# A change to a kernel

A Trainium2 kernel in raw Bass for eight cores. Each change is traced through the code before it is run; then its result is given, and at the end why.

## The inputs

From the reference program:

~~~python
D_MODEL = 1024
BATCH = 1
SEQ = 512
DEPTH = 2
N_EVEN = (DEPTH + 1) // 2
N_ODD = DEPTH // 2
D_FF = 2816
MIX_WIDTH = D_MODEL
ATTN_WIDTH = MIX_WIDTH // 2
DIFF_HEADS = 4
DIFF_HEAD_DIM = ATTN_WIDTH // (2 * DIFF_HEADS)
DIFF_V_DIM = 2 * DIFF_HEAD_DIM
POOL_WIDTH = MIX_WIDTH - ATTN_WIDTH
POOL_GROUPS = 4
POOL_GROUP_DIM = POOL_WIDTH // POOL_GROUPS
POOL_WINDOWS = (2, 4, 8, 16)
EVEN_IN = 3 * ATTN_WIDTH + POOL_WIDTH
CONV_WIDTH = 3
CONV_DIM = D_MODEL
Q_BLOCK = 128
EPS = 1e-6
kernel_name = "hybrid_diffattn_pool_shortconv_macaron"
_drawn_inputs = setup_inputs
def setup_inputs(seed: int = 0) -> dict:
    key = jax.random.key(seed)
    ks = iter(jax.random.split(key, 32))
    f32 = jnp.float32
    def nrm(shape, fan_in):
        return jax.random.normal(next(ks), shape, f32) * (fan_in ** -0.5)
    def gain(shape):
        return jnp.ones(shape, f32) + 0.05 * jax.random.normal(next(ks), shape, f32)
    return {
        "x": jax.random.normal(next(ks), (BATCH, SEQ, D_MODEL), f32),
        "ffn1_norm": gain((DEPTH, D_MODEL)),
        "ffn1_w_gate": nrm((DEPTH, D_MODEL, D_FF), D_MODEL),
        "ffn1_w_up": nrm((DEPTH, D_MODEL, D_FF), D_MODEL),
        "ffn1_w_down": nrm((DEPTH, D_FF, D_MODEL), D_FF),
        "ffn2_norm": gain((DEPTH, D_MODEL)),
        "ffn2_w_gate": nrm((DEPTH, D_MODEL, D_FF), D_MODEL),
        "ffn2_w_up": nrm((DEPTH, D_MODEL, D_FF), D_MODEL),
        "ffn2_w_down": nrm((DEPTH, D_FF, D_MODEL), D_FF),
        "mix_norm": gain((DEPTH, D_MODEL)),
        "even_w_in": nrm((N_EVEN, D_MODEL, EVEN_IN), D_MODEL),
        "even_w_out": nrm((N_EVEN, MIX_WIDTH, D_MODEL), MIX_WIDTH),
        "q_gain": gain((N_EVEN, DIFF_HEAD_DIM)),
        "k_gain": gain((N_EVEN, DIFF_HEAD_DIM)),
        "subln_gain": gain((N_EVEN, DIFF_V_DIM)),
        "lambda_q1": 0.1 * jax.random.normal(next(ks), (N_EVEN, DIFF_HEAD_DIM), f32),
        "lambda_k1": 0.1 * jax.random.normal(next(ks), (N_EVEN, DIFF_HEAD_DIM), f32),
        "lambda_q2": 0.1 * jax.random.normal(next(ks), (N_EVEN, DIFF_HEAD_DIM), f32),
        "lambda_k2": 0.1 * jax.random.normal(next(ks), (N_EVEN, DIFF_HEAD_DIM), f32),
        "w_pool": nrm((N_EVEN, POOL_GROUPS, POOL_GROUP_DIM, POOL_GROUP_DIM), POOL_GROUP_DIM),
        "pool_scale": gain((N_EVEN, POOL_WIDTH)),
        "odd_w_in": nrm((N_ODD, D_MODEL, 3 * CONV_DIM), D_MODEL),
        "conv_w": nrm((N_ODD, CONV_WIDTH, CONV_DIM), CONV_WIDTH),
        "odd_w_out": nrm((N_ODD, CONV_DIM, D_MODEL), CONV_DIM),
    }
def setup_inputs(seed=0):
    import zlib
    import numpy as np
    out = dict(_drawn_inputs(seed))
    spreads = {}
    factors = {'lambda_k2': 3.644}
    for name, (base, spread) in spreads.items():
        noise = np.random.default_rng([zlib.crc32(name.encode()), seed]).standard_normal(out[name].shape)
        drawn = base * np.exp(spread * noise) if base else spread * noise
        out[name] = __import__('jax').numpy.asarray(drawn.astype(out[name].dtype))
    for name, factor in factors.items():
        out[name] = (out[name] * factor).astype(out[name].dtype)
    return out
~~~

## The kernel

This version passes the check below. Parts that the changes do not touch are left out, as marked.

~~~python
from contextlib import ExitStack
import numpy as np
from concourse import mybir
F32 = mybir.dt.float32
F32R = mybir.dt.float32r
ALU = mybir.AluOpType
ACT = mybir.ActivationFunctionType
AX_X = mybir.AxisListType.X
CORES = 8
P = 128
D = 1024
T = 512
FF = 2816
NB = D // P
TB = T // P
FT = FF // P
GROUPS = (4, 3, 3, 3, 3, 3, 3)
HEADS = 4
HD = 64
WINDOWS = (2, 4, 8, 16)
CONV = 3
EPS = 1e-6
X_BLOCKS = (0, 1, 2, 4, 6, 8)
LAM_INIT = 0.8 - 0.6
MASKED = -1e30
OWN = T // CORES
ROWS = OWN + CONV - 1
POOL_ROWS = ROWS + max(WINDOWS) - 1
UNIT = 8 * P
CHUNK = 512
HALVES = D // CHUNK
HALF_NB = NB // 2
CHUNKS = [(c, min(CHUNK, FF - c)) for c in range(0, FF, CHUNK)]
RAW = 20
GX_SLOTS = 8
X_SLOTS = 2
EXTRA = GX_SLOTS + X_SLOTS
SPLIT = 4
MORE_SPLIT = 3
LAG = 2
LEAD = 3
PAIR_LEAD = 5
LAST_LEAD = 7
FFN_UNITS = 3 * D * FF // (P * UNIT)
U_GU = [3 * sum(GROUPS[:q]) for q in range(len(GROUPS))]
U_DOWN = [u + 2 * tiles for u, tiles in zip(U_GU, GROUPS)]
U_K = FFN_UNITS
U_Q = U_K + 4
U_V = U_Q + 4
U_U = U_V + 4
U_EVEN_OUT = U_U + 4
U_FFN = [U_EVEN_OUT + 8, U_EVEN_OUT + 8 + FFN_UNITS]
U_ODD = U_FFN[1] + FFN_UNITS
U_ODD_OUT = U_ODD + 24
U_FFN.append(U_ODD_OUT + 8)
ODD_ORDER = (("c", 0), ("h", 0), ("c", 1), ("h", 1), ("b", 0), ("b", 1))
ODD_END = {which: U_ODD + 4 * (i + 1) for i, which in enumerate(ODD_ORDER)}
ODD_END["c", 0] += 2
UNITS = U_FFN[2] + FFN_UNITS
FFN_GU = 2 * NB * FF // UNIT
FFN_DOWN = FFN_UNITS - FFN_GU
FIRST_EXTRA = U_U + RAW
BEFORE_X = 10
FIRST_MORE = U_EVEN_OUT + 4
MORE_OVER_H = 2
WHOLE = {U_EVEN_OUT, U_EVEN_OUT + 1, U_FFN[0], U_FFN[0] + 4}
WHOLE |= {U_ODD + u for u in (9, 14)} | {U_ODD_OUT + u for u in (1, 5)}
WHOLE |= {U_FFN[2] + u for u in (1, 3, 4, 9, 17, 25, 33)}
N_NORMS = 6
COL_CONV = N_NORMS * NB
COL_PSCALE = COL_CONV + CONV * NB
COL_QGAIN = COL_PSCALE + HEADS
COL_KGAIN, COL_SUB, N_COLS = COL_QGAIN + 1, COL_QGAIN + 2, COL_QGAIN + 3
# ... lines 74 to 80 stand in the diff
KV_BANK, Q_BANK, STAT_BANK, U_BANK = 0, 4, 5, 7
X_OWN_BANK = 6
KT_BANKS = (6, 7)
QT_BANK = 4
SCORE_BANK = 4
POOL_BANK = 7
WT_BANKS = (6, 6, 3, 3)
O_BANKS, OT_BANKS = (0, 2), (1, 3)
EVEN_OUT = ((0, 4), (0, 6), (1, 4), (0, 0), (1, 0), (0, 2), (1, 6), (1, 2))
PAIR_HEADS = 2
TURN_BANKS = (4, 5)
RES_BANKS = (6, 7)
ODD_BANKS = ((0, 1, 2), (6, 7, 3))
ZT_BANK, BT_BANK = 4, 5
FACTOR_BANK = 3
def tile_bank(t):
    return (*GATE_BANKS, DOWN_BANKS[0])[t] if t <= FIRST_TILES else GATE_BANKS[(t - FIRST_TILES - 1) % 2]
def tile_end(t, u, kinds):
    return u + kinds if t >= FIRST_TILES else len(FIRST_KS)
def down_order(tiles):
    early = range(len(DOWN_BANKS))
    return ([(m, k) for m in early for k in range(tiles - 1)] + [(m, tiles - 1) for m in early]
            + [(m, k) for m in range(len(DOWN_BANKS), NB) for k in range(tiles)])
def stream_plan():
    units = []
    def tile(name, layer, col):
        units.append([(name, layer, k, col, P) for k in range(NB)])
    def rows(name, layer, k, nk, col, width=CHUNK):
        units.append([(name, layer, k + j, col, width) for j in range(nk)])
    def chunk(name, layer, col, width=CHUNK, ks=(0, NB)):
        nk = UNIT // width
        for k in range(ks[0], ks[1], nk):
            rows(name, layer, k, nk, col, width)
    def ffn(which, layer):
        gate, up, down = (f"{which}_w_{kind}" for kind in ("gate", "up", "down"))
        for ks in ((0, HALF_NB), (HALF_NB, NB)):
            chunk(gate, layer, 0, CHUNK, ks)
            chunk(up, layer, 0, CHUNK, ks)
        for col, width in CHUNKS[1:]:
            chunk(gate, layer, col, width)
            chunk(up, layer, col, width)
        for n in range(HALVES):
            chunk(down, layer, n * CHUNK, CHUNK, (0, FT))
    def out_projection(name, order):
        for ks in order:
            for n in range(HALVES):
                chunk(name, 0, n * CHUNK, CHUNK, ks)
    for q, n in enumerate(GROUPS):
        first = sum(GROUPS[:q])
        if q == 0:
            for ks in FIRST_KS:
                units.append([(f"ffn1_w_{kind}", 0, k, t * P, P)
                              for k in ks for t in range(FIRST_TILES) for kind in ("gate", "up")])
        for t in range(max(first, FIRST_TILES), first + n):
            for kind in ("gate", "up"):
                tile(f"ffn1_w_{kind}", 0, t * P)
        tiles = [("ffn1_w_down", 0, first + k, m * P, P) for m, k in down_order(n)]
        for i in range(0, len(tiles), UNIT // P):
            units.append(tiles[i:i + UNIT // P])
    for col in (1, 0, 2, 3):
        chunk("even_w_in", 0, col * CHUNK)
    for n, k in EVEN_OUT:
        rows("even_w_out", 0, k, 2, n * CHUNK)
    ffn("ffn2", 0)
    ffn("ffn1", 1)
    for which, half in ODD_ORDER:
        col = "bch".index(which) * D + half * CHUNK
        if (which, half) == ("c", 0):
            for ks in ((0, HALF_NB), (HALF_NB, NB)):
                chunk("odd_w_in", 0, col, CHUNK, ks)
                chunk("odd_w_in", 0, col + D, CHUNK, ks)
        elif (which, half) != ("h", 0):
            chunk("odd_w_in", 0, col)
    out_projection("odd_w_out", ((0, HALF_NB), (HALF_NB, NB)))
    ffn("ffn2", 1)
    return units
def raw_slots():
    slots, uses, before = [], [], []
    last, count = {}, {}
    oldest = [u % RAW for u in sorted(range(FIRST_EXTRA, FIRST_EXTRA + RAW), key=lambda u: u + 3 * (u - RAW in WHOLE))]
    ring = []
    for i in range(GX_SLOTS // 2):
        ring += [RAW + 2 * i, RAW + 2 * i + 1, oldest[i]]
    ring += oldest[GX_SLOTS // 2:BEFORE_X] + [RAW + GX_SLOTS + i for i in range(X_SLOTS)] + oldest[BEFORE_X:]
    for u in range(UNITS):
        slot = u % RAW if u < FIRST_EXTRA else ring[(u - FIRST_EXTRA) % len(ring)]
        slots.append(slot)
        uses.append(count.get(slot, 0))
        before.append(last.get(slot))
        count[slot] = count.get(slot, 0) + 1
        last[slot] = u
    return slots, uses, before
def split_slots():
    slots, before, counts, last = [], [], [], {}
    count, first = 0, None
    for u in range(UNITS):
        if u in WHOLE:
            slots.append(None)
            before.append(None)
        else:
            if u < FIRST_MORE:
                slot = count % SPLIT
            else:
                first = count if first is None else first
                at = (count - first) % (SPLIT + MORE_SPLIT)
                slot = SPLIT + MORE_SPLIT - 1 - at if at < MORE_SPLIT else (first + at - MORE_SPLIT) % SPLIT
            slots.append(slot)
            before.append(last.get(slot))
            last[slot] = u
            count += 1
        counts.append(count)
    return slots, before, counts
def build(nc, x_in, stream, params, w_pool, lambdas, mask_in, windows_in, ident_in, pairs_in, halo_in, out):
    raw_slot, raw_use, slot_before = raw_slots()
    split_slot, split_before, split_count = split_slots()
    with ExitStack() as ctx:
        def sb(name, shape, dt=F32):
            return ctx.enter_context(nc.sbuf_tensor(name, shape, dt))
        def sem(name):
            return ctx.enter_context(nc.semaphore(name))
        with ExitStack() as later:
            def second_part(name, shape, dt=F32):
                return later.enter_context(nc.sbuf_tensor(name, shape, dt))
            raw_more = second_part("raw_more", [P, EXTRA, UNIT])
            split_more = second_part("split_more", [P, MORE_SPLIT, 2, UNIT], F32R)
        gx = sb("gx", [P, NB, 2, T], F32R)
        with ExitStack() as over_x:
            values = over_x.enter_context(nc.sbuf_tensor("values", [P, TB, T], F32))
            probs = over_x.enter_context(nc.sbuf_tensor("probs", [ROWS, 2, 2, T], F32))
        x = sb("x", [P, NB, T])
        with ExitStack() as over_h:
            def attention(name, shape):
                return over_h.enter_context(nc.sbuf_tensor(name, shape, F32))
            qk_tok = attention("qk_tok", [P, TB + 1, T])
            qk_square = attention("qk_square", [P, 2, T])
            qT = attention("qT", [P, HEADS, ROWS])
        h = sb("h", [P, GROUPS[0], 2, T], F32R)
        raw = sb("raw", [P, RAW, UNIT])
        whi = sb("whi", [P, SPLIT, UNIT], F32R)
        wlo = sb("wlo", [P, SPLIT, UNIT], F32R)
        with nc.sbuf_tensor("hs", [P, FT, 2, ROWS], F32R) as hs:
            pass
        with nc.sbuf_tensor("hs_pairs", [P, FT, 2, OWN], F32R) as hs_pairs:
            pass
        with nc.sbuf_tensor("kT", [P, HEADS, T], F32) as kT:
            pass
# ... lines 227 to 232 stand in the diff
            pass
        with nc.sbuf_tensor("wT", [P, HEADS, TB, ROWS], F32) as wT:
            pass
        gs = sb("gs", [P, NB, 2, ROWS], F32R)
        with nc.sbuf_tensor("pool_w", [P, HEADS, P], F32) as pool_w:
            pass
        ys = sb("ys", [P, NB, 2, ROWS], F32R)
        g32 = sb("g32", [P, NB, ROWS])
        x_tok = sb("x_tok", [ROWS, D])
        with ExitStack() as over_tok:
            over_tok.enter_context(nc.sbuf_tensor("other_tok", [P, 3, CHUNK], F32))
            gx_own = over_tok.enter_context(nc.sbuf_tensor("gx_own", [P, NB, 2, POOL_ROWS], F32R))
        act_tok = sb("act_tok", [P, 2, CHUNK])
        hid_tok = sb("hid_tok", [P, 2, CHUNK])
        square_tok = sb("square_tok", [P, 2, CHUNK])
        u_tok = hid_tok[0:POOL_ROWS, 0, :]
        mask = act_tok[0:ROWS, 0, :]
        windows = act_tok[0:POOL_ROWS, 1, 0:HEADS * ROWS].rearrange("p (a n) -> p a n", n=ROWS)
        pairs = sb("pairs", [P, OWN])
        repeat = sb("repeat", [OWN, P])
        ident = sb("ident", [P, P])
        ones = sb("ones", [P, P])
        halo = sb("halo", [P, 1])
        cols = sb("cols", [P, N_COLS])
        ms4, Rc = (sb(n, [P, TB]) for n in ("ms4", "Rc"))
        qk_ss, qk_ms, qk_rs = (sb(n, [P, TB + 1, 2 * HEADS]) for n in ("qk_ss", "qk_ms", "qk_rs"))
        o_ss, o_ms, o_rs = (sb(n, [ROWS, HEADS]) for n in ("o_ss", "o_ms", "o_rs"))
        ss, ms1, R2 = (sb(n, [ROWS, w]) for n, w in (("ss", 2), ("ms1", 1), ("R2", 1)))
        R2_pairs = sb("R2_pairs", [P, 1])
        warm = sb("warm", [P, 1])
        minus_half = sb("minus_half", [P, 2 * HEADS])
        mx, nbias, sums, rec = (sb(n, [ROWS, 2, 2]) for n in ("mx", "nbias", "sums", "rec"))
        lam_rows = sb("lam_rows", [ROWS, 4, HD])
        lam_prod = sb("lam_prod", [ROWS, 2, HD])
        lam_sum = sb("lam_sum", [ROWS, 2])
        lam_exp = sb("lam_exp", [ROWS, 2])
        lam_pair = sb("lam_pair", [ROWS, 2])
        sub_gain = sb("sub_gain", [P, 1])
        zb = sb("zb", [P, HALVES, HALF_NB, ROWS])
        ps = ctx.enter_context(nc.psum_tensor("ps", [P, 8, T], F32))
        raw_in = [sem(f"raw_in{i}") for i in range(RAW + EXTRA)]
        x_in_done = [sem(f"x_in{i}") for i in range(len(X_BLOCKS) - 1)]
        first_half, hi_first, lo_first = (sem(n) for n in ("first_half", "hi_first", "lo_first"))
        cols_in, consts_in, stored = (sem(n) for n in ("cols_in", "consts_in", "stored"))
        (consts, hi_done, lo_done, w_used, xhi_done, sq_done, acc_zero, sq_added, gx_ready,
         norm_spread, norm_ms, norm_root, norm_diagonal, norm_ps, norm_ready, gate_scaled, up_scaled,
         silu_done, h_new, hhi_done,
         h_ready, down_ps, x_new, gx_own_ready, kv_ps) = (sem(n) for n in (
             "consts hi_done lo_done w_used xhi_done sq_done acc_zero sq_added gx_ready "
             "norm_spread norm_ms norm_root norm_diagonal norm_ps norm_ready gate_scaled up_scaled "
             "silu_done h_new hhi_done "
             "h_ready down_ps x_new gx_own_ready kv_ps").split())
        (lam_sum_ready, lam_exp_ready, norm_stats, rc_ms, rc_ready, qk_squared, qk_summed, qk_factors,
         qk_normed, x_own_ps, x_own_ready, u_taken, kT_ps, kT_ready, qT_ps, qT_ready, v_ready,
         scores_ready, bias_ready, exp_done, probs_ready, wT_ps, wT_ready, o_ps, o_squared, o_summed, o_factors,
         o_normed, oT_ps, y_hi, y_ready, pooled_ps, pooled_ready, pool_ps, pool_scaled, pool_hi,
         pool_ready) = (sem(n) for n in (
             "lam_sum_ready lam_exp_ready norm_stats rc_ms rc_ready qk_squared qk_summed qk_factors "
             "qk_normed x_own_ps x_own_ready u_taken kT_ps kT_ready qT_ps qT_ready v_ready "
             "scores_ready bias_ready exp_done probs_ready wT_ps wT_ready o_ps o_squared o_summed o_factors "
             "o_normed oT_ps y_hi y_ready pooled_ps pooled_ready pool_ps pool_scaled pool_hi "
             "pool_ready").split())
        (tok_new, tok_squared, tok_norm, xT_ps, g32_new, ghi_done, gs_ready, tok_silu,
         hid_new, hidT_ps, hs_hi, hs_ready, c_taken, z_new, b_taken, zT_ps, bT_ps, z_taken, conv_new, conv_hi,
         conv_ready, factor_ps, factor_ready, pair_gate, pair_up, pair_ps, pair_silu, pair_new, pair_hi,
         pair_ready, pair_low, step, pool_step) = (sem(n) for n in (
             "tok_new tok_squared tok_norm xT_ps g32_new ghi_done gs_ready tok_silu "
             "hid_new hidT_ps hs_hi hs_ready c_taken z_new b_taken zT_ps bT_ps z_taken conv_new conv_hi "
             "conv_ready factor_ps factor_ready pair_gate pair_up pair_ps pair_silu pair_new pair_hi "
             "pair_ready pair_low step pool_step").split())
        def raw_unit(u):
            slot = raw_slot[u]
            return raw[:, slot, :] if slot < RAW else raw_more[:, slot - RAW, :]
        def split_unit(u):
            slot = split_slot[u]
            if slot < SPLIT:
                return whi[:, slot, :], wlo[:, slot, :]
            return split_more[:, slot - SPLIT, 0, :], split_more[:, slot - SPLIT, 1, :]
        def splittable(u, used):
            return u < UNITS and (split_before[u] is None or split_before[u] < used)
        def down_last(q, m):
            i = down_order(GROUPS[q]).index((m, GROUPS[q] - 1))
            return U_DOWN[q] + i // (UNIT // P), i % (UNIT // P) == UNIT // P - 1
        def down_count(q, m):
            blocks = [(g, b) for g in range(q + 1) for b in range(NB) if g < q or b <= m]
            return sum(not down_last(g, b)[1] for g, b in blocks)
        def hidden_count(f, c):
            return len(CHUNKS) * f + c + 1
        def up_end(f, c):
            return U_FFN[f] + sum(2 * NB * width // UNIT for _, width in CHUNKS[:c + 1])
        def gate_end(f, c):
            return up_end(f, c) - (NB * CHUNKS[c][1] // UNIT if c else HALF_NB * CHUNK // UNIT)
        def turn_end(s, n):
            if s in (0, 3):
                return (U_EVEN_OUT, U_ODD_OUT)[s // 3] + 6 + 2 * n
# ... lines 328 to 333 stand in the diff
        @block.sync
        def _(sp):
            def load(u):
                if slot_before[u] in WHOLE:
                    sp.wait_ge(w_used, slot_before[u] + 1)
                elif slot_before[u] is not None:
                    sp.wait_ge(lo_done, split_count[slot_before[u]])
                elif RAW <= raw_slot[u] < RAW + GX_SLOTS:
                    sp.wait_ge(w_used, U_V + (raw_slot[u] - RAW) // 2 + 1)
                elif raw_slot[u] == RAW + GX_SLOTS:
                    sp.wait_ge(o_ps, HEADS)
                sp.dma_start(raw_unit(u), stream[u]).then_inc(raw_in[raw_slot[u]], 16)
            def x_blocks(i):
                own = slice(X_BLOCKS[i], X_BLOCKS[i + 1])
                sp.dma_start(x[:, own, :], x_in[:, own, :]).then_inc(x_in_done[i], 16)
            sp.dma_start(raw_unit(0)[:, 0:CHUNK], stream[0, :, 0:CHUNK]).then_inc(first_half, 16)
            sp.dma_start(raw_unit(0)[:, CHUNK:], stream[0, :, CHUNK:]).then_inc(raw_in[raw_slot[0]], 16)
            x_blocks(1)
            for u in range(1, len(FIRST_KS)):
                load(u)
                x_blocks(u + 1)
            for dst, src in ((lam_rows[:, :, :], lambdas), (ident[:, :], ident_in), (mask, mask_in),
                             (windows, windows_in), (pool_w[:, :, :], w_pool), (halo[:, :], halo_in),
# ... lines 357 to 362 stand in the diff
                sp.dma_start(out[:, n * CHUNK:(n + 1) * CHUNK],
                             x_tok[0:OWN, n * CHUNK:(n + 1) * CHUNK]).then_inc(stored, 16)
            sp.wait_ge(stored, 16 * HALVES)
        N_CONSTS = 8 * 16
        @block.gpsimd
# ... lines 368 to 374 stand in the diff
                    pool.tensor_tensor(Rc[:, :], ms4[:, :], minus_half[:, 0:TB], ALU.pow).then_inc(norm_root, 1)
                pool.memset(acc[:, :], 0.0).then_inc(acc_zero, 1)
                pool.wait_ge(acc_zero, r + 1)
                for m in range(NB):
                    pool.wait_ge(sq_done, NB * r + m + 1)
                    pool.tensor_tensor(acc[:, :], acc[:, :], squares[:, m % 2, :],
                                       ALU.add).then_inc(sq_added, 1)
                    pool.wait_ge(sq_added, NB * r + m + 1)
            steps = [0]
            def then(instruction):
                steps[0] += 1
                instruction.then_inc(pool_step, 1)
                pool.wait_ge(pool_step, steps[0])
            def inverse_root(r, mean, total, count, power):
                then(pool.tensor_scalar(mean, total, 1.0 / count, EPS, ALU.mult, ALU.add))
                return pool.tensor_tensor(r, mean, power, ALU.pow)
            pool.wait_ge(rc_ms, 1)
            pool.tensor_tensor(Rc[:, :], ms4[:, :], minus_half[:, 0:TB], ALU.pow).then_inc(rc_ready, 1)
            for i in range(TB + 1):
                rows = P if i < TB else ROWS
                pool.wait_ge(qk_summed, i + 1)
                inverse_root(qk_rs[0:rows, i, :], qk_ms[0:rows, i, :], qk_ss[0:rows, i, :], HD,
                             minus_half[0:rows, :]).then_inc(qk_factors, 1)
            for i in range(HEADS // PAIR_HEADS):
                own = slice(i * PAIR_HEADS, (i + 1) * PAIR_HEADS)
                pool.wait_ge(o_summed, i + 1)
                inverse_root(o_rs[:, own], o_ms[:, own], o_ss[:, own], P,
                             minus_half[0:ROWS, 0:PAIR_HEADS]).then_inc(o_factors, 1)
            for s in range(len(TURN_NORM)):
                pool.wait_ge(tok_squared, 2 * s + 2)
                then(pool.tensor_tensor(ms1[:, :], ss[:, 0:1], ss[:, 1:2], ALU.add))
                inverse_root(R2[:, :], ms1[:, :], ms1[:, :], D, minus_half[0:ROWS, 0:1]).then_inc(tok_norm, 1)
        @block.tensor
        def _(pe):
            def wait_unit(u):
                if u in WHOLE:
                    pe.wait_ge(raw_in[raw_slot[u]], 16 * (raw_use[u] + 1))
                else:
                    pe.wait_ge(lo_done, split_count[u])
            def whole_product(dst, k, rows, u, i, width, begin, end):
                return pe.matmul(dst, g32[:, k, 0:rows], raw_unit(u)[:, i * width:(i + 1) * width], start=begin, stop=end)
            def tile_product(dst, u, i, moving_hi, moving_lo, begin, end):
                hi, lo = (w[:, i * P:(i + 1) * P] for w in split_unit(u))
                pe.matmul(dst, hi, moving_hi, start=begin, stop=False)
                pe.matmul(dst, hi, moving_lo, start=False, stop=False)
                return pe.matmul(dst, lo, moving_hi, start=False, stop=end)
            def row_product(dst, tokens_hi, tokens_lo, u, i, width, begin, end):
                hi, lo = (w[:, i * width:(i + 1) * width] for w in split_unit(u))
                pe.matmul(dst, tokens_hi, hi, start=begin, stop=False)
                pe.matmul(dst, tokens_hi, lo, start=False, stop=False)
                return pe.matmul(dst, tokens_lo, hi, start=False, stop=end)
            def pair_units(bank, tokens, u, ks, n_k, width=CHUNK):
                per_unit = UNIT // width
                dst = ps[:, bank, 0:width]
                for j, k in enumerate(range(*ks)):
                    if j % per_unit == 0:
                        wait_unit(u)
                    if u in WHOLE:
                        done = whole_product(ps[0:OWN, bank, 0:width], k, OWN, u, j % per_unit, width, False, False)
                    else:
                        hi, lo = (w[:, j % per_unit * width:(j % per_unit + 1) * width] for w in split_unit(u))
                        both = tokens[:, k, :, :].rearrange("p a n -> p (a n)")
                        pe.matmul(dst, both, hi, start=k == 0, stop=False)
                        done = pe.matmul(dst, both, lo, start=False, stop=k == n_k - 1)
                    if j % per_unit == per_unit - 1:
                        done.then_inc(w_used, 1)
                        u += 1
                return u
            def row_units(bank, tokens, u, ks, n_k, width=CHUNK, rows=ROWS, first_k=0, last_k=None):
                per_unit = UNIT // width
                last_k = n_k - 1 if last_k is None else last_k
                for j, k in enumerate(range(*ks)):
                    if j % per_unit == 0:
                        wait_unit(u)
                    dst, begin, end = ps[0:rows, bank, 0:width], k == first_k, k == last_k
                    if u in WHOLE:
                        done = whole_product(dst, k, rows, u, j % per_unit, width, begin, end)
                    else:
                        done = row_product(dst, tokens[:, k, 0, 0:rows], tokens[:, k, 1, 0:rows], u, j % per_unit,
                                           width, begin, end)
                    if j % per_unit == per_unit - 1:
                        done.then_inc(w_used, 1)
                        u += 1
                return u
            def square_sums(bank, signal):
                for tb in range(TB):
                    done = pe.matmul(ps[:, bank, tb:tb + 1], acc[:, tb * P:(tb + 1) * P], ones[:, 0:1],
                                     start=True, stop=True)
                done.then_inc(signal, 1)
            def first_tiles():
                banks = [tile_bank(t) + kind for t in range(FIRST_TILES) for kind in range(2)]
                hi, lo = split_unit(0)
                pe.wait_ge(hi_first, 1)
                pe.wait_ge(xhi_done, 1)
                for i, bank in enumerate(banks):
                    pe.matmul(ps[:, bank, :], hi[:, i * P:(i + 1) * P], gx[:, 0, 0, :], start=True, stop=False)
                pe.wait_ge(gx_ready, 1)
                for i, bank in enumerate(banks):
                    pe.matmul(ps[:, bank, :], hi[:, i * P:(i + 1) * P], gx[:, 0, 1, :], start=False, stop=False)
                pe.wait_ge(lo_first, 1)
                for i, bank in enumerate(banks):
                    pe.matmul(ps[:, bank, :], lo[:, i * P:(i + 1) * P], gx[:, 0, 0, :], start=False, stop=False)
                for u, ks in enumerate(FIRST_KS):
                    if u == len(FIRST_KS) - 1:
                        pe.wait_ge(sq_added, NB)
                        square_sums(SPREAD_BANK, norm_spread)
                    wait_unit(u)
                    for k in ks[u == 0:]:
                        pe.wait_ge(gx_ready, k + 1)
                        for i, bank in enumerate(banks):
                            done = tile_product(ps[:, bank, :], u, k % 2 * len(banks) + i,
                                                gx[:, k, 0, :], gx[:, k, 1, :], False, k == NB - 1)
                    done.then_inc(w_used, 1)
                pe.wait_ge(norm_diagonal, 1)
                pe.matmul(ps[:, SPREAD_BANK, :], ones[:, :], gbuf[:, :], start=True, stop=True).then_inc(norm_ps, 1)
            def gate_up(t, u):
                if t > FIRST_TILES:
                    pe.wait_ge(up_scaled, t - 1 if t > FIRST_TILES + 2 else t - FIRST_TILES)
                for kind in range(2):
                    wait_unit(u + kind)
                    for k in range(NB):
                        done = tile_product(ps[:, tile_bank(t) + kind, :], u + kind, k,
                                            gx[:, k, 0, :], gx[:, k, 1, :], k == 0, k == NB - 1)
                    done.then_inc(w_used, 1)
            def down(q, u0):
                tiles, per_unit = GROUPS[q], UNIT // P
                if q == 0:
                    pe.wait_ge(up_scaled, FIRST_TILES + 1)
                for i, (m, k) in enumerate(down_order(tiles)):
                    tile = NB * q + m
                    if k == 0 and tile >= len(DOWN_BANKS):
                        pe.wait_ge(x_new, tile - len(DOWN_BANKS) + 1)
                    if i % per_unit == 0:
                        wait_unit(u0 + i // per_unit)
                    if m == 0:
                        pe.wait_ge(h_ready, sum(GROUPS[:q]) + k + 1)
                    done = tile_product(ps[:, DOWN_BANKS[tile % len(DOWN_BANKS)], :], u0 + i // per_unit, i % per_unit,
                                        h[:, k, 0, :], h[:, k, 1, :], k == 0, k == tiles - 1)
                    if i % per_unit == per_unit - 1:
# ... lines 514 to 522 stand in the diff
                    if q or t >= FIRST_TILES:
                        gate_up(sum(GROUPS[:q]) + t, U_GU[q] + 2 * t)
                down(q, U_DOWN[q])
            def all_tokens(u0, j):
                wait_unit(u0 + j)
                ks = (2 * j, 2 * j + 1)
                if j < NB // 2 - 1:
                    order = [(k, tb) for k in ks for tb in range(TB)]
                else:
                    order = [(k, tb) for tb in range(TB) for k in ks]
                pe.wait_ge(gx_ready, NB + ks[1] + 1)
                for k, tb in order:
                    own = slice(tb * P, (tb + 1) * P)
                    done = row_product(ps[:, KV_BANK + tb, :], gx[:, k, 0, own], gx[:, k, 1, own],
                                       u0 + j, k - ks[0], CHUNK, k == 0, k == NB - 1)
                    if k == NB - 1 and tb < TB - 1:
                        done.then_inc(kv_ps, 1)
                done.then_inc(w_used, 1)
            pe.wait_ge(up_scaled, FT)
            for j in range(4):
                if j == 2:
                    pe.wait_ge(x_new, len(GROUPS) * NB)
                    pe.wait_ge(sq_added, 2 * NB)
                    square_sums(STAT_BANK, norm_stats)
                all_tokens(U_K, j)
            row_units(Q_BANK, gx, U_Q, (0, NB), NB)
            pe.wait_ge(consts_in, N_CONSTS)
            for m in range(NB):
                done = pe.transpose(ps[0:ROWS, X_OWN_BANK + m // HALF_NB, m % HALF_NB * P:(m % HALF_NB + 1) * P],
                                    x[:, m, 0:ROWS], ident[:, :])
            done.then_inc(x_own_ps, 1)
            pe.wait_ge(gx_own_ready, 1)
            pe.wait_ge(qk_squared, TB)
            all_tokens(U_V, 0)
            def scores(hd):
                if hd:
                    pe.wait_ge(exp_done, hd)
                for c in range(2):
                    part = slice(c * HD, (c + 1) * HD)
                    done = pe.matmul(ps[0:ROWS, SCORE_BANK + c, :], qT[part, hd, :], kT[part, hd, :],
                                     start=True, stop=True)
                done.then_inc(scores_ready, 1)
            def transpose_weights(hd):
                pe.wait_ge(probs_ready, hd + 1)
                if hd:
                    pe.wait_ge(wT_ready, hd)
                for kb in range(TB):
                    done = pe.transpose(ps[:, WT_BANKS[hd], kb * ROWS:(kb + 1) * ROWS],
                                        probs[:, hd % 2, 0, kb * P:(kb + 1) * P], ident[0:ROWS, 0:ROWS])
                done.then_inc(wT_ps, 1)
            def weigh_values(hd):
                pe.wait_ge(wT_ready, hd + 1)
                for kb in range(TB):
                    done = pe.matmul(ps[0:ROWS, O_BANKS[hd // PAIR_HEADS], hd * P:(hd + 1) * P], wT[:, hd, kb, :],
                                     values[:, kb, hd * P:(hd + 1) * P], start=kb == 0, stop=kb == TB - 1)
                done.then_inc(o_ps, 1)
            pe.wait_ge(x_own_ready, 2)
            for tb in range(TB):
                pe.wait_ge(qk_normed, tb + 1)
                if tb >= 2:
                    pe.wait_ge(kT_ready, tb - 1)
                for hd in range(HEADS):
                    done = pe.transpose(ps[:, KT_BANKS[tb % 2], hd * P:(hd + 1) * P],
                                        qk_tok[:, tb, hd * P:(hd + 1) * P], ident[:, :])
                done.then_inc(kT_ps, 1)
            pe.wait_ge(qk_normed, TB + 1)
            for hd in range(HEADS):
                done = pe.transpose(ps[:, QT_BANK, hd * ROWS:(hd + 1) * ROWS],
                                    qk_tok[0:ROWS, TB, hd * P:(hd + 1) * P], ident[0:ROWS, 0:ROWS])
            done.then_inc(qT_ps, 1)
            all_tokens(U_V, 1)
            pe.wait_ge(kT_ready, TB)
            pe.wait_ge(qT_ready, 1)
            pe.wait_ge(rc_ms, 1)
            scores(0)
            all_tokens(U_V, 2)
            scores(1)
            transpose_weights(0)
            all_tokens(U_V, 3)
            scores(2)
# ... lines 603 to 759 left out
        def _(act):
            rounded = [0]
            def ahead(used, before=UNITS):
                while rounded[0] < before and splittable(rounded[0], used):
# ... lines 764 to 768 left out
                    if split_before[u] is not None:
                        act.wait_ge(w_used, split_before[u] + 1)
# ... lines 771 to 783 left out
            act.wait_ge(consts, 1)
            act.activation(warm[:, :], ones[:, 0:1], ACT.Silu)
# ... lines 786 to 838 left out
            act.wait_ge(w_used, U_Q)
# ... lines 840 to 842 left out
            act.wait_ge(w_used, U_V)
# ... lines 844 to 891 left out
            for tb in range(TB):
                if tb < TB - 1:
                    act.wait_ge(kv_ps, TB - 1 + tb + 1)
                else:
                    act.wait_ge(w_used, U_U)
# ... lines 897 to 901 left out
            act.wait_ge(w_used, U_U + 4)
# ... lines 903 to 945 left out
            def ffn(f, s):
                for c, (_, width) in enumerate(CHUNKS):
                    ahead(gate_end(f, c) - LAG)
                    act.wait_ge(w_used, gate_end(f, c))
# ... lines 950 to 961 left out
            def last_ffn():
# ... lines 963 to 974 left out
                for c, (_, width) in enumerate(CHUNKS):
                    for kind, (end, dst, taken) in enumerate(((gate_end(2, c), act_tok, pair_gate),
# ... lines 977 to 982 left out
                        act.wait_ge(w_used, end)
# ... lines 984 to 996 left out
                for n in range(HALVES):
                    end = turn_end(4, n)
                    ahead(end - LAG)
                    act.wait_ge(w_used, end)
# ... lines 1001 to 1011 left out
            def take_c(half, end):
                ahead(end - LAG)
                act.wait_ge(w_used, end)
# ... lines 1015 to 1017 left out
            def take_b(half, end):
                ahead(end - LAG)
                act.wait_ge(w_used, end)
# ... lines 1021 to 1043 left out
        def _(dve):
# ... lines 1045 to 1086 left out
            dve.tensor_scalar(ms4[:, :], ps[:, SPREAD_BANK, 0:TB], 1.0 / D, EPS, ALU.mult,
# ... lines 1088 to 1094 left out
            dve.tensor_copy(R[:, :], ps[:, SPREAD_BANK, :]).then_inc(norm_ready, 1)
            dve.wait_ge(norm_ready, 1)
            def hidden(t, slot, u):
                bank = tile_bank(t)
                ahead(tile_end(t, u, 1) - LAG)
                dve.wait_ge(w_used, tile_end(t, u, 1))
                dve.tensor_tensor(gbuf[:, :], ps[:, bank, :], R[:, :], ALU.mult).then_inc(gate_scaled, 1)
                ahead(tile_end(t, u, 2) - LAG)
                dve.wait_ge(w_used, tile_end(t, u, 2))
# ... lines 1104 to 1113 left out
            for q, tiles in enumerate(GROUPS):
                for t in range(tiles):
                    hidden(sum(GROUPS[:q]) + t, t, U_GU[q] + 2 * t)
                for m in range(NB):
                    unit, ends = down_last(q, m)
                    ahead(unit + 1 - LAG)
                    if ends:
                        dve.wait_ge(w_used, unit + 1)
# ... lines 1122 to 1226 left out
            def residual(s, n, coefficient):
                lead(turn_end(s, n))
                dve.wait_ge(w_used, turn_end(s, n))
# ... lines 1230 to 1259 left out
            def ffn(f, s):
                dve.wait_ge(tok_norm, s + 1)
                for c, (_, width) in enumerate(CHUNKS):
# ... lines 1263 to 1267 left out
                    dve.wait_ge(w_used, up_end(f, c))
# ... lines 1269 to 1277 left out
            def last_ffn():
# ... lines 1279 to 1300 left out
                for n in range(HALVES):
                    half = slice(n * CHUNK, (n + 1) * CHUNK)
                    dve.wait_ge(w_used, turn_end(4, n))
# ... lines 1304 to 1313 left out
            def gate_h(half, end):
                lead(end)
                dve.wait_ge(w_used, end)
# ... lines 1317 to 1366 left out
        for name, layer, k, col, width in blocks:
# ... lines 1368 to 1385 left out
    for core in range(CORES):
# ... lines 1387 to 1414 left out
~~~

## The check

Each version is built for the chip and then run in the instruction-level simulator with its race detector on. The run must end, and the outputs must be finite and agree with the reference within bounds. A version can fail by a data race, a semaphore race, a deadlock, NaN or inf, wrong values, a read of memory that it has not written, or a refusal by the build. The simulator fills memory that was never written with NaN and refuses most reads of bytes that still belong to an earlier tile.

## Change 1, to the kernel above

~~~diff
--- before.py
+++ after.py
@@ -74,7 +74,8 @@
 TURN_NORM = (2, 3, 4, 5)
 FIRST_TILES = 2
 FIRST_KS = ((0, 1), (2, 3), (4, 5), (6, 7))
-WARM = 14
+WARM = 12
+PACED_FROM = 8
 GATE_BANKS = (0, 2)
 DOWN_BANKS = (4, 5, 6, 7)
 SPREAD_BANK = 7
@@ -227,6 +228,8 @@
         R = sb("R", [P, T])
         acc = sb("acc", [P, T])
         gbuf = sb("gbuf", [P, T])
+        with nc.sbuf_tensor("warm_ones", [P, 2 * P], F32R) as warm_ones:
+            pass
         ubuf = sb("ubuf", [P, T])
         squares = sb("squares", [P, 2, T])
         with nc.sbuf_tensor("gs_pairs", [P, NB, 2, OWN], F32R) as gs_pairs:
@@ -328,6 +331,8 @@
             return U_FFN[{1: 0, 2: 1, 4: 2}[s]] + FFN_GU + (n + 1) * FFN_DOWN // HALVES
         def xT(n):
             return ps[:, TURN_BANKS[n], 0:HALF_NB * ROWS].rearrange("p (k n) -> p k n", n=ROWS)
+        def paced_after(u):
+            return (2 * (u - PACED_FROM) + 2) // 3 + 2 if u >= PACED_FROM else 0
         def spread(columns, width):
             return columns.unsqueeze(2).to_broadcast([P, columns.shape[1], width])
         block = ctx.enter_context(nc.Block())
@@ -357,6 +362,8 @@
                              (pairs[:, :], pairs_in[:, 0:OWN]), (repeat[:, :], pairs_in[0:OWN, OWN:])):
                 sp.dma_start(dst, src).then_inc(consts_in, 16)
             for u in range(4, UNITS):
+                if u < RAW and paced_after(u) > 0:
+                    sp.wait_ge(w_used, paced_after(u))
                 load(u)
             for n in range(HALVES):
                 sp.wait_ge(tok_new, 2 * 4 + n + 1)
@@ -368,7 +375,8 @@
         def _(pool):
             pool.memset(ones[:, :], 1.0).then_inc(consts, 1)
             pool.memset(minus_half[:, :], -0.5).then_inc(consts, 1)
-            pool.wait_ge(consts, 2)
+            pool.memset(warm_ones[:, :].bitcast(F32), 1.0).then_inc(consts, 1)
+            pool.wait_ge(consts, 3)
             for r in range(2):
                 if r:
                     pool.wait_ge(norm_ms, 1)
@@ -514,9 +522,15 @@
                         done.then_inc(w_used, 1)
                     elif k == tiles - 1:
                         done.then_inc(down_ps, 1)
-            pe.wait_ge(consts, 1)
-            for _ in range(WARM):
-                pe.matmul(ps[:, SPREAD_BANK, 0:P], ones[:, :], ones[:, :], start=True, stop=True)
+            pe.wait_ge(consts, 3)
+            for width in (2 * ROWS, ROWS, 2 * P, 2 * ROWS):
+                for i in range(WARM):
+                    pe.matmul(ps[:, SPREAD_BANK, 0:width], warm_ones[:, i % 2 * P:i % 2 * P + P],
+                              warm_ones[:, 0:width], start=True, stop=True)
+            for i in range(WARM):
+                width = ROWS if i % 2 else 2 * ROWS
+                pe.matmul(ps[:, SPREAD_BANK, 0:width], warm_ones[:, i % 2 * P:i % 2 * P + P],
+                          warm_ones[:, 0:width], start=True, stop=True)
             first_tiles()
             for q, tiles in enumerate(GROUPS):
                 for t in range(tiles):
~~~

### Trace

**Step 1. The hunks, in order.**
- Constants: `WARM` goes from 14 to 12, and `PACED_FROM = 8` is new.
- `warm_ones`, F32R `[P, 2 * P]`, is opened and closed just before `ubuf`.
- `paced_after(u)` is a new helper returning a count for `w_used`.
- Sync: a new `sp.wait_ge(w_used, paced_after(u))` for u below `RAW`.
- Pool: a third memset, into `warm_ones` through `.bitcast(F32)`, increments `consts`. The pool's wait becomes 3.
- PE: its wait on `consts` becomes 3. Fourteen fp32 matmuls become 60 F32R matmuls into `ps[:, SPREAD_BANK, 0:width]`.

**Step 2. Names and shapes.** `PACED_FROM` and `WARM` are module constants, and `ROWS` = 64 + 3 - 1 = 66. The widths are 132, 66, 256, 132, then 132 and 66 alternating. The stationary slice is columns 0:128 or 128:256 of a 256-column tensor, and the moving slice `warm_ones[:, 0:width]` reaches 256 at most. Both are in bounds. The output is at most 256 fp32 columns, inside one 512-column bank. `ps` is F32, the contraction spans 128 partitions, and both operands are in SBUF. The shapes are legal.

**Step 3. Space and the alias.** The `with ... as warm_ones: pass` block closes before `ubuf` opens, so `warm_ones` (256 × 4 = 1024 bytes per partition) lies on the first half of `ubuf` (2048 bytes). The final footprint does not grow. The question is then who else touches those bytes, and when.

Larger closed blocks share this region. `hs` needs 22 × 2 × 66 × 4 = 11616 bytes from the base of `R`, and `kT` needs 8192 bytes, which is exactly R, acc, gbuf and ubuf. By their names those serve the mixer and the later FFNs, after the first FFN. `ubuf` is the near neighbour.

**Step 4. Could a write of `ubuf` meet the warm-up reads?** The printed part of `hidden` waits `dve.wait_ge(w_used, tile_end(t, u, 1))`, writes `gbuf`, then waits `dve.wait_ge(w_used, tile_end(t, u, 2))` before the up half. For t = 0, `tile_end` returns `len(FIRST_KS)` = 4. PE raises `w_used` only in `first_tiles`, after all the warm matmuls in its stream.

The Trainium skill's TensorE page states that MATMULs start and complete in program order. So `w_used` = 4 implies that all 60 reads are over, and that the pool's memset is over too, since PE waited for `consts` = 3. The line that writes `ubuf` itself is left out (1104 to 1113), as is the earlier DVE and ACT code. Nothing printed writes `ubuf` earlier: the norm uses `acc`, `squares` and `gbuf`.

**Step 5. Who writes `warm_ones` before PE reads it?** `pool.memset(warm_ones[:, :].bitcast(F32), 1.0)` fills all 256 columns of all 128 partitions. F32 and F32R have equal width, so the view covers every byte. PE's `wait_ge(consts, 3)` needs all three memsets. No NaN is read.

**Step 6. Can `consts` be met by different increments?** All the printed increments come from the pool, in queue order: `ones`, `minus_half`, `warm_ones`. `act.wait_ge(consts, 1)` still needs only the first.

The GPSIMD page of the Trainium skill warns that consecutive Pool instructions are no barrier between cores, but an instruction's increment comes only when all eight cores complete. The first two memsets already carried this shape with a threshold of 1 while a second increment followed. Thresholds 1 and 3 name a prefix and the full set, with one engine incrementing. The pool's own first uses of `ones` or `minus_half` stand behind 3. PE's later uses of `ones` in `square_sums` stand behind 3 as well, which is stricter than 1.

**Step 7. PSUM bank 7.** The warm matmuls write bank 7 with `start=True, stop=True`. The tiles in `first_tiles` use `tile_bank(0)`+kind and `tile_bank(1)`+kind, which are banks 0, 1, 2 and 3. PE next writes bank 7 in `square_sums(SPREAD_BANK, norm_spread)`, again with start set, which clears the bits of the whole bank on the written quadrants. Each of its columns is a single complete product, so stale columns do not add in.

DVE reads `ps[:, SPREAD_BANK, 0:TB]`. Its wait is left out, but `norm_spread` is the signal raised for it, after the warm-up in PE order. No second engine has cause to touch bank 7 earlier.

**Step 8. Pacing numbers.** For u = 4 to 7 the function returns 0, so there is no wait.
- u = 8: (0 + 2)//3 + 2 = 2.
- u = 9: 4//3 + 2 = 3.
- u = 10: 6//3 + 2 = 4.
- u = 12: 10//3 + 2 = 5.
- u = 15: 16//3 + 2 = 7.
- u = 19: 24//3 + 2 = 10.

From u = 20 the test `u < RAW` is false.

**Step 9. Can pacing deadlock?** Unit 19 needs ten units consumed, numbers 0 to 9, all issued earlier on the same queue. Units 0 to 3 are `first_tiles`, 4 to 7 are tiles 2 and 3, and 8 to 11 are the down units of group 0. In `down_order(4)` the first 16 entries are the four early blocks, so units 8 and 9 meet no `x_new` wait (`tile >= len(DOWN_BANKS)` is false for m below 4). They need `h_ready` from DVE, hence `hidden`.

Could the splitter block on an unloaded unit before doing that work? `splittable` demands `split_before[u] < used`, which with four slots means u - 4 < used, and the printed `act.wait_ge(w_used, split_before[u] + 1)` asks for u - 3. Against the pacing this is 5 versus 2 at u = 8, 9 versus 5 at u = 12, and 16 versus 10 at u = 19. So any unit a splitter may await already has its load released. The x blocks and constant DMAs stand before the loop and are not delayed. No cycle.

**Step 10. Is `w_used` a sound counter for SP?** Only PE increments it, one per unit and in unit order: `done.then_inc(w_used, 1)` in `first_tiles`, `gate_up` and `down`. A threshold has one meaning.

**Step 11. F32R operand legality.** Both operands share the dtype F32R, and every width is even. The open point is that the producer writes the bytes as F32, while the split buffers are declared F32R. Whether the build demands an F32R-typed producer, the Trainium skill does not say. The value 1.0 loses nothing in any rounding. This is a residual doubt that no printed line settles.

**Step 12. Weighing.** The warm-up results are discarded, so values cannot move, and the pacing only delays loads. The riskiest new access is the read of `warm_ones` on `ubuf`'s bytes, closed by `dve.wait_ge(w_used, tile_end(t, u, 2))`. The remaining doubt is a build refusal over the bitcast memset feeding F32R matmuls. The forecast is a pass.

Verdict before the run: it passes the check (chance of passing: 77 in 100).

### Result

The version passed the check. It also gave the right result on a Trainium2 chip.

## Why change 1 passed

A near version failed with a data race:

~~~text
RaceCondition: Single-core race (core 0)
WRITE(squares) without proper synchronization with prior op READ(warm_ones) which is PE instruction #28, but this WRITE is only synchronized with PE instructions through #0.
Prior Instruction I-845 :  PE Matmult out=[dt.float32@ps_set+3584:[[4096, 128], [1, 256]]] in=[dt.float32r@warm_ones_set:[[256, 128], [1, 256]], dt.float32r@warm_ones_set+128:[[256, 128], [1, 128]]] start_tensor_calc=True stop_tensor_calc=True tile_size=(128, 128) tile_position=(0, 0) 
[cut]
~~~

From that version to this one:

~~~diff
--- before.py
+++ after.py
@@ -229,7 +229,7 @@
         acc = sb("acc", [P, T])
         gbuf = sb("gbuf", [P, T])
-        ubuf = sb("ubuf", [P, T])
         with nc.sbuf_tensor("warm_ones", [P, 2 * P], F32R) as warm_ones:
             pass
+        ubuf = sb("ubuf", [P, T])
         squares = sb("squares", [P, 2, T])
         with nc.sbuf_tensor("gs_pairs", [P, NB, 2, OWN], F32R) as gs_pairs:
~~~

The riskiest spot is the alias. The `warm_ones` block closes at once, so the next tensor allocated takes the same bytes: here `ubuf`, whose first 1024 of 2048 bytes per partition are the warm-up operand. PE reads them in 60 matmuls that stand before `first_tiles()`. In `hidden`, `dve.wait_ge(w_used, tile_end(t, u, 1))` needs 4 for t = 0, and those counts are raised only behind the warm-up. The line that writes `ubuf` is left out; likely it stands behind this wait or the second one, also 4.

The near version allocated `ubuf` before the block, so the bytes fell to `squares`. The message names that pair: WRITE(squares) against READ(warm_ones), PE instruction #28. Its output at `ps_set+3584` is bank 7 (7 × 512), and its 256-wide output belongs to the `2 * P` round of the warm-up. The squares are formed early for the norm, and the message says that write was synchronized with PE only through #0. The first write of `squares` is in left-out lines.

The deciding rule, from the code and the message: a closed allocation lends its bytes to whatever is allocated next, and where the closed tensor is used first, as `warm_ones` is, the other tensor's first write must be ordered after its last read.

The trace in hindsight. Steps 3 and 4 decided it: the alias on `ubuf` and the `w_used` count of 4. No step's conclusion is false, but step 4's "only in `first_tiles`" holds only for the first four counts: `gate_up`, `down` and later helpers raise `w_used` too, all after the warm-up in PE order. The numbers recount: 60 matmuls, paced counts 2, 3, 4, 5, 7 and 10, splitter needs 5, 9 and 16, 11616 bytes for `hs`. The pass settles step 11's doubt for this case: the build takes F32R operands filled by a memset through `.bitcast(F32)`, and the chip run gave right values. Step 4 rested on the left-out write of `ubuf`, and step 7 on the left-out DVE wait for bank 7; step 4 named `squares` as used by the norm without noting that it is the next neighbour.

To carry over. When scratch is placed in a block closed at once and is used before its neighbours, find which tensor is allocated next on those bytes and check that its first write is ordered after the scratch's last read, as here by a wait for a count raised after it; swapping two allocation lines can change the answer.
